# A change to a kernel

A Trainium2 kernel in raw Bass. Each change is traced through the code before it is run; then its result is given, and at the end why.

## The inputs

From the reference program:

~~~python
D_MODEL = 1024
BATCH = 1
SEQ = 128
DEPTH = 2
DEC_BATCH = 1
DEC_SEQ = 256
PAST_LEN = 128
GRID_W = 64
N_MIXERS = 2
N_RWKV_LAYERS = (DEPTH + 1) // 2
N_NA_LAYERS = DEPTH // 2
HEAD_DIM = 64
N_HEADS = D_MODEL // HEAD_DIM
DECAY_LORA = 64
ICLR_LORA = 64
GATE_LORA = 128
WIN_ROWS = 8
WIN_COLS = 16
N_GROUPS = 4
EXPERTS_PER_GROUP = 4
N_EXPERTS = N_GROUPS * EXPERTS_PER_GROUP
TOP_K_IN_GROUP = 2
D_EXPERT = 256
N_MOD = 6
NORM_EPS = 1e-6
GN_EPS = 64e-5
ATTN_BLOCK = 128
kernel_name = 'bidir_rwkv7_natten_hmoe_step'
~~~

The reference program's inputs, by name, type and shape:

~~~text
x_prompt: float32 [1, 128, 1024]
x_sample: float32 [1, 256, 1024]
c: float32 [1, 1024]
state_rwkv: float32 [1, 1, 2, 16, 64, 64]
cache_na_k: float32 [1, 1, 128, 16, 64]
cache_na_v: float32 [1, 1, 128, 16, 64]
c_ctx: float32 [1024]
norm_mix: float32 [2, 1024]
norm_ffn: float32 [2, 1024]
ada_w: float32 [2, 1024, 6144]
ada_b: float32 [2, 6144]
rwkv_mu: float32 [1, 6, 1024]
rwkv_w_r: float32 [1, 1024, 1024]
rwkv_w_k: float32 [1, 1024, 1024]
rwkv_w_v: float32 [1, 1024, 1024]
rwkv_w_o: float32 [1, 1024, 1024]
rwkv_w0: float32 [1, 2, 1024]
rwkv_w1: float32 [1, 2, 1024, 64]
rwkv_w2: float32 [1, 2, 64, 1024]
rwkv_a0: float32 [1, 2, 1024]
rwkv_a1: float32 [1, 2, 1024, 64]
rwkv_a2: float32 [1, 2, 64, 1024]
rwkv_g1: float32 [1, 1024, 128]
rwkv_g2: float32 [1, 128, 1024]
rwkv_k_k: float32 [1, 1024]
rwkv_k_a: float32 [1, 1024]
rwkv_r_k: float32 [1, 16, 64]
rwkv_lnx_g: float32 [1, 1024]
rwkv_lnx_b: float32 [1, 1024]
na_w_qkv: float32 [1, 1024, 3072]
na_w_o: float32 [1, 1024, 1024]
na_rpb: float32 [1, 16, 15, 31]
moe_w_grp: float32 [2, 1024, 4]
moe_b_grp: float32 [2, 4]
moe_w_exp: float32 [2, 1024, 16]
moe_b_exp: float32 [2, 16]
moe_w1: float32 [2, 16, 1024, 256]
moe_w3: float32 [2, 16, 1024, 256]
moe_w2: float32 [2, 16, 256, 1024]
final_norm: float32 [1024]
~~~

## The kernel

This version passes the check below. Parts that the changes do not touch are left out, as marked.

~~~python
from contextlib import ExitStack
import numpy as np
import concourse.bass as bass
from concourse import mybir
F32 = mybir.dt.float32
BF16 = mybir.dt.bfloat16
I32 = mybir.dt.int32
ALU = mybir.AluOpType
ACT = mybir.ActivationFunctionType
AX = mybir.AxisListType
P = 128
D = 1024
DC = D // P
CTX, LAT = 128, 256
T = CTX + LAT
NT = T // P
H, HD = 16, 64
NS = 6
PIECE = 2048
NE, DE = 16, 256
OVER = 2 * T // (P + 1)
BLOCKS = NE + OVER
# ... lines 23 to 26 left out
GRID, ROWS = 64, LAT // 64
# ... lines 28 to 33 left out
S_Y, S_PF, S_PB, S_AF, S_AB, S_R, S_K, S_V, S_NKK = range(9)
NSLAB = 9
def constants():
# ... lines 37 to 66 left out
    col = np.arange(GRID)
# ... lines 68 to 82 left out
        self.slab = sb("slab", [P, NSLAB, SLAB])
        self.ring = sb("ring", [P, NS, PIECE])
        self.ws = sb("ws", [P, 9984])
        self.ident = sb("ident", [P, P])
# ... lines 87 to 102 left out
        self.psum = ctx.enter_context(nc.psum_tensor("psum", [P, 8, 512], F32))
# ... lines 104 to 128 left out
    def whole(src, parts=DC):
# ... lines 130 to 170 left out
def load_piece(k, eng, n, first=0):
    if n >= len(k.plan) or k.plan[n] is None:
        return
    slot, before = n % NS, n - NS
# ... lines 175 to 179 left out
    for dst, src in k.plan[n](slot):
# ... lines 181 to 192 left out
def phase_inputs(k):
# ... lines 194 to 197 left out
    rows = [k.ws[0:n, 128 * i:128 * i + 128] for i, n in enumerate((128, 48, 96))]
# ... lines 199 to 266 left out
def phase_ada(k, layer):
    nc = k.nc
    first = k.taken
    k.taken += 24
    multiplied, copied, turned, added = (k.sem(f"ada{layer}_{n}") for n in ("multiplied", "copied", "turned", "added"))
    rows = k.ws[0:2, 0:48 * P]
    acc = k.psum[:, NS, 0:96]
    @k.block()
    def _(block):
# ... lines 276 to 308 left out
        def _(dve):
            dve.wait_ge(turned, 1)
            bias = k.vec[:, V_ADAB + 48 * layer:V_ADAB + 48 * layer + 48]
            nc.vector.tensor_tensor(k.mod[:], acc.rearrange("p (j s) -> p j s", s=2),
                                    bias.unsqueeze(2).to_broadcast([P, 48, 2]), ALU.add).then_inc(added, 1)
def phase_norm(k, name, x_slab, h_slab, tmp_slab, v_gain, mod_at):
# ... lines 315 to 323 left out
    def _(block):
        @block.scalar
        def _(act):
# ... lines 327 to 330 left out
            if mod_at is not None:
                for c in range(4, DC):
                    act.wait_ge(scaled, c - 3)
                    for s, (t0, t1) in enumerate(((0, CTX), (CTX, T))):
                        nc.scalar.activation(h[:, c, t0:t1], tmp[:, c, t0:t1], ACT.Identity,
                                             bias=k.mod[:, mod_at + c, s:s + 1], scale=gs[:, c, s:s + 1]).then_inc(out_act, 1)
# ... lines 337 to 365 left out
def phase_rwkv_project(k):
    nc = k.nc
    first = k.taken
# ... lines 369 to 374 left out
    r3, k3, v3 = k.act3(S_R), k.act3(S_K), k.tok3(S_V)
# ... lines 376 to 460 left out
def phase_rwkv_rates(k):
    nc = k.nc
    first = k.taken
# ... lines 464 to 472 left out
    norm2, norm, inverse = (k.ws[0:H, 2200 + T * i:2200 + T * i + T] for i in range(3))
    mid = [k.ws[:, 3356 + 24 * d:3356 + 24 * d + 24] for d in range(2)]
    state = k.ws[0:HD, 3410:3410 + 2 * D]
    k3, kk, sq = k.act3(S_K), k.act3(S_NKK), k.act3(S_AF)
# ... lines 477 to 480 left out
    def _(block):
        @block.tensor
        def _(pe):
            w = take_piece(k, pe, first)
            def outer(i, src):
                for d in range(2):
                    rows = slice(HD * d, HD * d + HD)
                    for c in range(DC):
                        o = 16 * i + 8 * d + c
                        if c >= 3:
                            pe.wait_ge(z_read, o - 2)
                        elif i:
                            pe.wait_ge(z_read, 8 * (2 * i + d - 1))
                        nc.tensor.matmul(z_bank(d, c), w[rows, D * i + c * P:D * i + c * P + P], src[rows, :],
                                         start=True, stop=True).then_inc(z_done, 1)
# ... lines 496 to 523 left out
        def _(act):
# ... lines 525 to 536 left out
            for d in range(2):
                dst = k.act3((S_AF, S_AB)[d])
                for c in range(DC):
                    act.wait_ge(z_done, 16 + 8 * d + c + 1)
                    nc.scalar.activation(dst[:, c, :], z_bank(d, c), ACT.Sigmoid,
                                         bias=k.vec[:, V_A0 + 8 * d + c:V_A0 + 8 * d + c + 1]).then_inc(z_read, 1)
# ... lines 543 to 581 left out
def phase_scan(k):
# ... lines 583 to 587 left out
    exp_ok, staged, rate_ok, ar_ok, tmp_ok, kb_ok = (pair(n) for n in ("exp_ok", "staged", "rate_ok", "ar_ok", "tmp_ok", "kb_ok"))
    a_done, a_ok, t_done, t_ok, x_done, x_ok, xt_done, xt_ok = (
        pair(n) for n in ("a_done", "a_ok", "t_done", "t_ok", "x_done", "x_ok", "xt_done", "xt_ok"))
    x_init, r_done, r_ok, u_done, u_ok, y_done, y_ok = (
        pair(n) for n in ("x_init", "r_done", "r_ok", "u_done", "u_ok", "y_done", "y_ok"))
    khat_ok, kt_done, kt_ok, s_done, s_copied, s_out, s_step, s_ok = (
# ... lines 594 to 599 left out
        n, after = TILE[step][d], TILE[min(step + 1, 2)][d]
# ... lines 601 to 636 left out
    def _(block):
        @block.tensor
        def _(pe):
            for step in range(3):
                with pe.Fori(0, 2) as half:
                    for odd in range(2):
                        q = 2 * half + odd
                        for d, b in enumerate(D2):
# ... lines 645 to 647 left out
                            for g in range(2):
                                for e in range(2):
                                    rows = slice(64 * e, 64 * e + 64)
# ... lines 651 to 686 left out
                        for d, b in enumerate(D2):
                            pe.wait_ge(staged[d], at(step, q, 2, 2))
                            pe.wait_ge(xt_ok[d], at(step, q, NL, NL))
                            for u in range(4):
                                e, c = u // 2, u % 2
                                rows = slice(64 * e, 64 * e + 64)
# ... lines 693 to 726 left out
                        for d, b in enumerate(D2):
                            if step < 2:
                                pe.wait_ge((s_copied, s_step)[step][d], (step + 1) * q + (step + 1))
                            for u in range(4):
                                e, c = u // 2, u % 2
                                rows = slice(64 * e, 64 * e + 64)
# ... lines 733 to 739 left out
        def _(act):
            def exps(d, q, n, odd):
# ... lines 742 to 744 left out
                ins = (exc, inc, inc) if d == 0 else (inc, exc, exc)
                for dst, src, sign in zip((ar[:, :, 0, :], ar[:, :, 1, :], kb[:, 0, :, :]), ins, (-1, -1, 1)):
                    nc.scalar.activation(dst, src, ACT.Exp, scale=DECAY * (sign if d == 0 else -sign)).then_inc(exp_ok[d], 1)
            for d in range(2):
                exps(d, 0, TILE[0][d], 0)
            for step in range(3):
                with act.Fori(0, 2) as half:
                    for odd in range(2):
# ... lines 753 to 756 left out
                        for l in range(NL):
                            for d, b in enumerate(D2):
                                act.wait_ge(xt_done[d], at(step, q, NL, l + 1))
                                if l == 0:
                                    nc.scalar.copy(b.xt, k.psum[:, b.bank + 2, :].rearrange("p (u t) -> p u t", u=4)).then_inc(xt_ok[d], 1)
# ... lines 762 to 764 left out
                        for d, b in enumerate(D2):
                            act.wait_ge(r_done[d], at(step, q, 1, 1))
                            nc.scalar.copy(b.r.rearrange("p (e c) n -> p e (c n)", e=2), k.psum[:, b.bank:b.bank + 2, 0:P]).then_inc(r_ok[d], 1)
                        if step < 2:
                            for d, b in enumerate(D2):
                                act.wait_ge(kt_done[d], at(step, q, 1, 1))
                                nc.scalar.copy(b.kt.rearrange("p g c f -> p (g c f)"), k.psum[:, b.bank + 3, :]).then_inc(kt_ok[d], 1)
                        for d, b in enumerate(D2):
                            act.wait_ge(u_done[d], at(step, q, 1, 1))
                            nc.scalar.copy(b.u.rearrange("p u n -> p (u n)"), k.psum[:, b.bank + 2, 0:256]).then_inc(u_ok[d], 1)
                        if step == 0:
                            for d, b in enumerate(D2):
                                act.wait_ge(s_done[d], at(step, q, 1, 1))
                                nc.scalar.copy(b.s_ctx[:, bass.ds(2 * q, 2), :].rearrange("p c n -> p (c n)"), k.psum[:, b.bank + 1, 0:P]).then_inc(s_copied[d], 1)
        @block.vector
        def _(dve):
            def scaled(d, q, n, odd, ahead, part):
# ... lines 782 to 785 left out
                if part == 0:
                    dve.wait_ge(exp_ok[d], 3 * ahead + 3)
                    nc.vector.tensor_tensor(ar[:, :, 0, :], ar[:, :, 0, :], nkk, ALU.mult).then_inc(ar_ok[d], 1)
                    nc.vector.tensor_tensor(ar[:, :, 1, :], ar[:, :, 1, :], r, ALU.mult).then_inc(ar_ok[d], 1)
                elif part == 1:
                    for c in range(2):
                        nc.vector.tensor_scalar(b.tmp[:, c, :], b.a[:, bass.ds(2 * q + c, 1), toks].squeeze(1),
                                                k.vec[:, bass.ds(2 * q + (V_KA + c), 1)], k.omka[:, bass.ds(2 * q + c, 1)],
                                                ALU.mult, ALU.add).then_inc(tmp_ok[d], 1)
                    dve.wait_ge(tmp_ok[d], 3 * ahead + 2)
                    nc.vector.tensor_tensor(b.tmp, b.tmp, key, ALU.mult).then_inc(tmp_ok[d], 1)
                else:
                    dve.wait_ge(rate_ok[d], ahead + 1)
                    nc.vector.scalar_tensor_tensor(kb[:, 1, :, :], b.rate, -1.0, kb[:, 0, :, :], ALU.mult, ALU.mult).then_inc(kb_ok[d], 1)
                    dve.wait_ge(tmp_ok[d], 3 * ahead + 3)
                    dve.wait_ge(kb_ok[d], 2 * ahead + 1)
# ... lines 802 to 808 left out
            for step in range(3):
                with dve.Fori(0, 2) as half:
                    for odd in range(2):
                        q = 2 * half + odd
                        for d, b in enumerate(D2):
                            for g, dst in enumerate((b.ak, b.ab)):
                                dve.wait_ge(a_done[d], at(step, q, 2, g + 1))
                                src = k.psum[:, b.bank + 2 * g:b.bank + 2 * g + 2, :].rearrange("p e (c g t) -> p (e c) g t", c=2, g=2)
                                dst = dst.rearrange("p e c g t -> p (e c) g t")
                                for part, cols in ((slice(0, P), b.late), (b.early, b.early)):
                                    mask = k.causal[part, d, :, cols].unsqueeze(1).to_broadcast([part.stop - part.start, 4, 2, 64])
                                    nc.vector.tensor_tensor(dst[part, :, :, cols], src[part, :, :, cols], mask, ALU.mult).then_inc(a_ok[d], 1)
                        for l in range(NL):
# ... lines 822 to 830 left out
                            for d, b in enumerate(D2):
# ... lines 832 to 840 left out
                                nc.vector.tensor_tensor(early, early, src, ALU.add).then_inc(x_ok[d], 1)
# ... lines 842 to 844 left out
                        if step == 1:
                            for d, b in enumerate(D2):
# ... lines 847 to 849 left out
                                dve.wait_ge(s_done[d], at(1, q, 1, 1))
                                nc.vector.tensor_tensor(b.s, b.s0, w_end, ALU.mult).then_inc(s_step[d], 1)
                                dve.wait_ge(s_step[d], 2 * q + 1)
                                nc.vector.tensor_tensor(b.s, b.s, k.psum[:, b.bank + 1, 0:P].rearrange("p (c n) -> p c n", c=2),
                                                        ALU.add).then_inc(s_step[d], 1)
                                dve.wait_ge(s_step[d], 2 * q + 2)
                                nc.vector.tensor_tensor(k.s0t[:, d, bass.ds(2 * q, 2), :], b.s, w_mid, ALU.mult).then_inc(s_ok[d], 1)
                        for d, b in enumerate(D2):
# ... lines 858 to 861 left out
                            for e in range(2):
                                rows = slice(64 * e, 64 * e + 64)
# ... lines 864 to 867 left out
                                else:
                                    nc.vector.tensor_tensor(y, y, src, ALU.add).then_inc(y_ok[d], 1)
        @block.gpsimd
        def _(pool):
# ... lines 872 to 878 left out
            for step in range(3):
                with pool.Fori(0, 2) as half:
                    for odd in range(2):
# ... lines 882 to 886 left out
                        for d, b in enumerate(D2):
                            n = TILE[step][d]
                            nc.gpsimd.tensor_copy(b.v.rearrange("p c e n -> p (c e n)"),
                                                  k.tok3(S_V)[:, n, bass.ds(256 * q, 256)]).then_inc(staged[d], 1)
                            if step == 2:
                                pool.wait_ge(s_ok[d], 4)
                            nc.gpsimd.tensor_copy(b.s0, k.s0t[:, d, bass.ds(2 * q, 2), :]).then_inc(staged[d], 1)
                        if step < 2:
                            for d, b in enumerate(D2):
# ... lines 896 to 898 left out
                                for g in range(2):
                                    nc.gpsimd.tensor_tensor(b.kbs[odd][:, g, :, :], b.kbs[odd][:, g, :, :], w_end, ALU.mult).then_inc(khat_ok[d], 1)
# ... lines 901 to 904 left out
        def _(sp):
            new = k.a["new_state"][0, 0]
            with sp.Fori(0, 4) as q:
                for d, b in enumerate(D2):
                    sp.wait_ge(s_copied[d], q + 1)
                    dst = new[d][bass.ds(4 * q, 4)]
                    for e in range(2):
                        sp.dma_start(dst.rearrange("(c e) i j -> e i c j", e=2)[e],
                                     b.s_ctx[64 * e:64 * e + 64, bass.ds(2 * q, 2), :]).then_inc(s_out[d], 16)
            for d in range(2):
                sp.wait_ge(s_out[d], 128)
def residual(k, dve, x, c, acc, gate_at, sem):
    for s, (t0, t1) in enumerate(((0, CTX), (CTX, T))):
        k.nc.vector.scalar_tensor_tensor(x[:, c, t0:t1], acc[:, t0:t1], k.mod[:, gate_at + c, s:s + 1], x[:, c, t0:t1],
                                         ALU.mult, ALU.add).then_inc(sem, 1)
def phase_rwkv_out(k):
    nc = k.nc
    first = k.taken
# ... lines 923 to 926 left out
    (block_in, cast_in, x_in, rates_sum, bonus_a, bonus_b, bonus_t, mean_done, less_mean, y_squared, var_done, var_eps, var_root,
     rstd_ok, bonus_done, bonus_read, vt_done, bonus_ok, rs_done, y_scaled, y_affine, y_bonus, g_done, y_gated, x_turned, x_read,
     o_done, o_read, omka2_ok) = (k.sem("post_" + n) for n in names)
# ... lines 930 to 934 left out
    af, ab, r3, k3, v3, xt, x = (k.act3(S_AF), k.act3(S_AB), k.act3(S_R), k.act3(S_K), k.tok3(S_V), k.tok3(S_NKK), k.act3(S_AB))
    @k.block()
    def _(block):
        @block.tensor
        def _(pe):
# ... lines 940 to 981 left out
            for o in range(DC):
# ... lines 983 to 992 left out
                last.then_inc(o_done, 1)
                k.used[first + 1 + o // 2] = (o_done, o + 1)
        @block.sync
        def _(sp):
# ... lines 997 to 999 left out
            sp.dma_start(k.ws[0:H, 1160:1160 + D], k.a["c_headcast"]).then_inc(cast_in, 16)
            prefetch(k, sp, first, first + 9)
        @block.gpsimd
        def _(pool):
            for g in range(4):
                nc.gpsimd.tensor_tensor(tb[:, 2 * g:2 * g + 2, :], af[:, 2 * g:2 * g + 2, :], ab[:, 2 * g:2 * g + 2, :], ALU.add).then_inc(rates_sum, 1)
        @block.scalar
        def _(act):
            for c in range(DC):
# ... lines 1009 to 1012 left out
                nc.scalar.copy(af[:, c, :], k.psum[:, 3 + c % 2, 0:T]).then_inc(bonus_read, 1)
            act.wait_ge(var_eps, 1)
            nc.scalar.activation(root, var, ACT.Sqrt).then_inc(var_root, 1)
            for c in range(DC):
                act.wait_ge(x_turned, c + 1)
                nc.scalar.copy(x[:, c, :], k.psum[:, 3 + c % 2, 0:T]).then_inc(x_read, 1)
# ... lines 1019 to 1023 left out
        def _(dve):
            nc.vector.tensor_scalar(omka2, k.omka[:], 2.0, None, ALU.mult).then_inc(omka2_ok, 1)
            dve.wait_ge(omka2_ok, 1)
            for c in range(DC):
                dve.wait_ge(mean_done, c + 1)
                nc.vector.scalar_tensor_tensor(y[:, c, :], k.psum[:, c % 2, 0:T], -1.0 / HD, y[:, c, :], ALU.mult, ALU.add).then_inc(less_mean, 1)
                dve.wait_ge(rates_sum, c // 2 + 1)
                nc.vector.tensor_scalar(tb[:, c, :], tb[:, c, :], k.vec[:, V_KA + c:V_KA + c + 1], omka2[:, c:c + 1],
                                        ALU.mult, ALU.add).then_inc(bonus_a, 1)
                dve.wait_ge(bonus_a, c + 1)
                nc.vector.tensor_tensor(tb[:, c, :], tb[:, c, :], k3[:, c, :], ALU.mult).then_inc(bonus_b, 1)
# ... lines 1035 to 1042 left out
            nc.vector.tensor_scalar(var, k.psum[0:H, 2, 0:T], 1.0 / HD, GN_EPS, ALU.mult, ALU.add).then_inc(var_eps, 1)
            dve.wait_ge(var_root, 1)
            nc.vector.reciprocal(rstd, root).then_inc(rstd_ok, 1)
            for c in range(DC + 1):
# ... lines 1047 to 1049 left out
                if c:
                    b = c - 1
                    dve.wait_ge(y_affine, b + 1)
                    nc.vector.tensor_tensor(y[:, b, :], y[:, b, :], af[:, b, :], ALU.add).then_inc(y_bonus, 1)
# ... lines 1054 to 1057 left out
            for o in range(DC):
                dve.wait_ge(o_done, o + 1)
                residual(k, dve, x, o, k.psum[:, 5 + o % 2, 0:T], 16, o_read)
def phase_router(k, layer, h_slab):
# ... lines 1062 to 1066 left out
    h, rows = k.act3(h_slab), k.tok3(S_R)
    w = k.ws[:, 0:DC * 20].rearrange("p (c n) -> p c n", c=DC)
    bias, order = k.ws[:, 160:180], k.ws[:, 180:192].rearrange("p (n j) -> p n j", n=NT)
    count = k.ws[:, 1024:1024 + P]
    token = k.ws[:, 1024 + P:1024 + P + NT]
    at = [192]
# ... lines 1073 to 1083 left out
    at[0] = 1200
# ... lines 1085 to 1094 left out
    def _(block):
        @block.sync
        def _(sp):
            for n, lo, hi in (("grp", 0, 4), ("exp", 4, 20)):
                sp.dma_start(w[:, :, lo:hi], a["moe_w_" + n][layer].rearrange("(c p) n -> p c n", p=P)).then_inc(w_in, 16)
                sp.dma_start(bias[:, lo:hi], a["moe_b_" + n][layer].partition_broadcast(P)).then_inc(b_in, 16)
            sp.dma_start(k.ws[:, 180:192], a["c_order"]).then_inc(b_in, 16)
            sp.dma_start(k.ws[:, 1024:1024 + P + NT], a["c_count"]).then_inc(b_in, 16)
            for n in range(NT):
                sp.wait_ge(rows_read, 2 * n + 2)
                sp.dma_start(a["h_rows"][P * n:P * n + P, :], rows[:, n, :]).then_inc(rows_out, 16)
# ... lines 1106 to 1134 left out
        def _(act):
            for i in range(2 * NT):
                act.wait_ge(rows_turned, i + 1)
                nc.scalar.copy(rows[:, i // 2, 512 * (i % 2):512 * (i % 2) + 512], k.psum[:, 3 + i % 4, :]).then_inc(rows_read, 1)
            act.wait_ge(step, 3)
            nc.scalar.activation(gexp, rel, ACT.Exp).then_inc(exps, 1)
            act.wait_ge(step, SECOND)
            nc.scalar.activation(e2, m2, ACT.Exp).then_inc(exps, 1)
# ... lines 1143 to 1146 left out
        def _(dve):
            n = [0]
            def then(ins):
                n[0] += 1
                ins.then_inc(step, 1)
# ... lines 1152 to 1179 left out
            nc.vector.tensor_tensor(both.rearrange("p (n e) -> p n e", n=NT), pick[:, 0], pick[:, 1], ALU.add).then_inc(chosen, 1)
# ... lines 1181 to 1186 left out
            total = k.psum[:, 7, 3 * NE:4 * NE]
            then(nc.vector.tensor_scalar(over, total, float(P) + 0.5, None, ALU.is_ge))
            then(nc.vector.tensor_scalar(over_at, total, 2.0 * P + 0.5, None, ALU.is_ge))
            then(nc.vector.tensor_tensor(over, over, over_at, ALU.add))
            then(nc.vector.tensor_tensor_scan(over_sum, over, over, 0.0, ALU.add, ALU.max))
# ... lines 1192 to 1194 left out
            then(nc.vector.tensor_reduce(found, flags, AX.X, ALU.add))
            then(nc.vector.tensor_scalar(k.overflow_expert[:], found, -1.0, None, ALU.add))
# ... lines 1197 to 1199 left out
            then(nc.vector.tensor_tensor(high, high, part, ALU.add))
            then(nc.vector.scalar_tensor_tensor(pos, high, -float(P), rank, ALU.mult, ALU.add))
            then(nc.vector.tensor_scalar(over_sum, over_at, NE - 1.0, None, ALU.add))
            then(nc.vector.tensor_tensor(over_sum, over_sum, count[:, 0:NE], ALU.subtract))
            then(nc.vector.tensor_tensor(blk, high, over_sum.unsqueeze(1).to_broadcast([P, NT, NE]), ALU.add))
            then(nc.vector.tensor_tensor(blk, blk, part, ALU.mult))
            then(nc.vector.tensor_tensor(blk, blk, count[:, 0:NE].unsqueeze(1).to_broadcast([P, NT, NE]), ALU.add))
            for src, dst in ((pos, pos_f), (blk, blk_f)):
                for i in range(2):
                    then(nc.vector.tensor_tensor(part, pick[:, i], src, ALU.mult))
                    then(nc.vector.tensor_reduce(dst[:, i], part, AX.X, ALU.add))
            pf, bf = pos_f.rearrange("p k n -> p (k n)"), blk_f.rearrange("p k n -> p (k n)")
            then(nc.vector.tensor_tensor(in_blk, count[:, 0:BLOCKS].unsqueeze(1).to_broadcast([P, 2 * NT, BLOCKS]),
                                         bf.unsqueeze(2).to_broadcast([P, 2 * NT, BLOCKS]), ALU.is_equal))
            for i in range(2):
                both_n = in_blk[:, NT * i:NT * i + NT, :]
                ins = nc.vector.tensor_tensor(both_n, both_n, token.unsqueeze(2).to_broadcast([P, NT, BLOCKS]), ALU.mult)
                if i:
                    ins.then_inc(placed, 1)
                else:
                    then(ins)
            nc.vector.tensor_tensor(in_pos, count.unsqueeze(1).to_broadcast([P, 2 * NT, P]),
                                    pf.unsqueeze(2).to_broadcast([P, 2 * NT, P]), ALU.is_equal).then_inc(placed, 1)
            then(nc.vector.scalar_tensor_tensor(slot_f.rearrange("p k n -> p (k n)"), bf, float(P), pf, ALU.mult, ALU.add))
            then(nc.vector.tensor_copy(k.slots[:], slot_f.rearrange("p k n -> p (k n)")))
            dve.wait_ge(listed, 1)
            then(nc.vector.tensor_copy(k.block_tokens[:], k.psum[:, 0, 0:BLOCKS]))
SECOND = 17
WEIGHT_AT = 1184
def phase_moe(k, layer):
    nc, a = k.nc, k.a
    first = k.taken
    k.taken += 66
    names = ("gathered0", "gathered1", "y_out0", "y_out1", "turned", "turn_read", "h_done", "silu_ok", "hid_ok", "y_done", "y_half0", "y_half1")
    gathered0, gathered1, y_out0, y_out1, turned, turn_read, h_done, silu_ok, hid_ok, y_done, y_half0, y_half1 = (
        k.sem(f"moe{layer}_{n}") for n in names)
    gathered, y_out = (gathered0, gathered1), (y_out0, y_out1)
    rows = [k.slab[:, S_R, D * i:D * i + D] for i in range(2)]
    cols_ = [k.slab[:, S_PF, D * i:D * i + D].rearrange("p (c s) -> p c s", c=DC) for i in range(2)]
    ys = [k.slab[:, S_PB, D * i:D * i + D] for i in range(2)]
    silu = [k.ws[:, 2048 + 256 * i:2304 + 256 * i].rearrange("p (f s) -> p f s", f=2) for i in range(2)]
    hid = [k.ws[:, 3072 + 256 * i:3328 + 256 * i].rearrange("p (f s) -> p f s", f=2) for i in range(2)]
    def w1_at(b):
        return 3 * b - 1 if b else 0
    def w3_at(b):
# ... lines 1245 to 1251 stand in the diff
        def _(pe):
            def arrived(i, place):
                pe.wait_ge(k.ring_in[place % NS], i * 16 + k.arrival[first + place])
                return k.ring[:, place % NS, :]
            def turn(i, b):
                pe.wait_ge(gathered[b % 2], 16 * i + 16 * (b // 2 + 1))
                if b:
                    pe.wait_ge(turn_read, 4 * i + 2 * b)
                for c in range(DC):
                    last = nc.tensor.transpose(k.psum[:, c // 4, P * (c % 4):P * (c % 4) + P],
                                               rows[b % 2][:, P * c:P * c + P], k.ident[:])
                last.then_inc(turned, 1)
            def inner(i, b):
                w1, w3 = piece_cols(arrived(i, w1_at(b))), piece_cols(arrived(i, w3_at(b)))
                pe.wait_ge(turn_read, 4 * i + (2 * b + 2))
                if b >= 2:
                    pe.wait_ge(hid_ok, 2 * i + (b - 1))
                for j, w in enumerate((w1, w3)):
                    for f in range(2):
                        for c in range(DC):
                            last = nc.tensor.matmul(k.psum[:, 2 + b % 2, P * (2 * j + f):P * (2 * j + f) + P],
                                                    w[:, c, P * f:P * f + P], cols_[b % 2][:, c, :], start=c == 0, stop=c == DC - 1)
                last.then_inc(h_done, 1)
            def outer(i, b):
                w2 = arrived(i, w2_at(b)).rearrange("p (f n) -> p f n", f=2)
                pe.wait_ge(hid_ok, 2 * i + (b + 1))
                if b >= 2:
                    pe.wait_ge(y_half0, 2 * i + (b - 1))
                    pe.wait_ge(y_half1, 2 * i + (b - 1))
                for half in range(2):
                    for f in range(2):
                        last = nc.tensor.matmul(k.psum[:, 4 + 2 * (b % 2) + half, :], hid[b % 2][:, f, :],
                                                w2[:, f, 512 * half:512 * half + 512], start=f == 0, stop=f == 1)
                last.then_inc(y_done, 1)
            turn(0, 0)
            inner(0, 0)
            turn(0, 1)
# ... lines 1289 to 1301 stand in the diff
            for b in range(BLOCKS):
                k.used[first + w1_at(b)] = k.used[first + w3_at(b)] = (h_done, b + 1)
                k.used[first + w2_at(b)] = (y_done, b + 1)
        @block.sync
        def _(sp):
            k.overflow = [sp.value_load(k.overflow_expert[0:1, j:j + 1], min_val=0, max_val=NE - 1) for j in range(OVER)]
            body = [(6, "moe_w3", 2, [(h_done, 1)]), (7, "moe_w2", 1, [(h_done, 1), (y_done, 0)]),
                    (8, "moe_w1", 3, [(h_done, 2)]), (9, "moe_w3", 3, [(h_done, 2)]),
                    (10, "moe_w2", 2, [(y_done, 1)]), (11, "moe_w1", 4, [(h_done, 3)])]
            with sp.Fori(0, 6) as i:
                for place, name, e, waits in body:
# ... lines 1313 to 1315 left out
                    src = a[name][layer][bass.ds(2 * i + e, 1)].rearrange("e r n -> (e r) n").rearrange("(c p) n -> p c n", p=P)
                    dst = k.ring[:, place % NS, :].rearrange("p (c n) -> p c n", c=2 if name == "moe_w2" else DC)
                    sp.dma_start(dst, src).then_inc(k.ring_in[place % NS], 16)
            prefetch(k, sp, first + 36, first + 66)
        @block.gpsimd
        def _(pool):
            def put(b):
                pool.wait_ge(y_half0, b + 1)
                pool.wait_ge(y_half1, b + 1)
                pool.dma_start(a["y_rows"][P * b:P * b + P, :], ys[b % 2]).then_inc(y_out[b % 2], 16)
            for b in range(BLOCKS):
                if b >= 2:
# ... lines 1328 to 1337 stand in the diff
        def _(act):
            def turn_out(i, b):
                act.wait_ge(turned, 2 * i + (b + 1))
                if b >= 2:
                    act.wait_ge(h_done, 2 * i + (b - 1))
                for g in range(2):
                    nc.scalar.copy(cols_[b % 2][:, 4 * g:4 * g + 4, :], k.psum[:, g, :].rearrange("p (c s) -> p c s", c=4)).then_inc(turn_read, 1)
            def gate(i, b):
                act.wait_ge(h_done, 2 * i + (b + 1))
                if b >= 2:
                    act.wait_ge(hid_ok, 2 * i + (b - 1))
                nc.scalar.activation(silu[b % 2], k.psum[:, 2 + b % 2, 0:2 * P].rearrange("p (f s) -> p f s", f=2),
                                     ACT.Silu).then_inc(silu_ok, 1)
            def store(i, b):
                act.wait_ge(y_done, 2 * i + (b + 1))
                if b >= 2:
                    act.wait_ge(y_out[b % 2], 16 * i + 16 * (b // 2))
                nc.scalar.copy(ys[b % 2][:, 0:512], k.psum[:, 4 + 2 * (b % 2), :]).then_inc(y_half0, 1)
            turn_out(0, 0)
            gate(0, 0)
            turn_out(0, 1)
# ... lines 1359 to 1371 stand in the diff
        @block.vector
        def _(dve):
            def hidden(i, b):
                dve.wait_ge(silu_ok, 2 * i + (b + 1))
                if b >= 2:
                    dve.wait_ge(y_done, 2 * i + (b - 1))
                nc.vector.tensor_tensor(hid[b % 2], silu[b % 2], k.psum[:, 2 + b % 2, 2 * P:4 * P].rearrange("p (f s) -> p f s", f=2),
                                        ALU.mult).then_inc(hid_ok, 1)
            def store(i, b):
                dve.wait_ge(y_done, 2 * i + (b + 1))
                if b >= 2:
                    dve.wait_ge(y_out[b % 2], 16 * i + 16 * (b // 2))
                nc.vector.tensor_copy(ys[b % 2][:, 512:D], k.psum[:, 5 + 2 * (b % 2), :]).then_inc(y_half1, 1)
# ... lines 1385 to 1395 stand in the diff
def phase_moe_out(k, layer, x_slab):
    nc, a = k.nc, k.a
    fetched = [k.sem(f"moe{layer}_fetched{n}") for n in range(NT)]
    weighed, summed, y_turned, x_added = (k.sem(f"moe{layer}_{n}") for n in ("weighed", "summed", "y_turned", "x_added"))
    got = [k.tok3(S_R), k.tok3(S_PF)]
    x = k.act3(x_slab)
    weight = k.ws[:, WEIGHT_AT:WEIGHT_AT + 2 * NT].rearrange("p (k n) -> p k n", k=2)
    @k.block()
    def _(block):
        @block.gpsimd
        def _(pool):
            for n in range(NT):
                for i in range(2):
                    nc.gpsimd.indirect_dma_start(got[i][:, n, :], None, a["y_rows"],
                                                 bass.IndirectOffsetOnAxis(ap=k.slots[:, NT * i + n:NT * i + n + 1], axis=0)).then_inc(fetched[n], 16)
        @block.tensor
        def _(pe):
            for n in range(NT):
                pe.wait_ge(summed, n + 1)
                for c in range(DC):
                    last = nc.tensor.transpose(k.psum[:, c, P * n:P * n + P], got[1][:, n, P * c:P * c + P], k.ident[:])
# ... lines 1417 to 1419 left out
        def _(dve):
            for n in range(NT):
# ... lines 1422 to 1424 left out
                nc.vector.scalar_tensor_tensor(got[1][:, n, :], got[1][:, n, :], weight[:, 1, n:n + 1], got[0][:, n, :],
                                               ALU.mult, ALU.add).then_inc(summed, 1)
# ... lines 1427 to 1429 left out
def phase_qkv(k):
    nc, a = k.nc, k.a
    first = k.taken
# ... lines 1433 to 1438 left out
    h, q3, k3, v3 = k.act3(S_Y), k.act3(S_PF), k.act3(S_PB), k.tok3(S_V)
    new_k = k.ws[:, 0:D]
    pad = k.ws[0:H, 1024:1024 + 15 * P].rearrange("h (r n) -> h r n", r=15)
    cap = k.ws[:, 3000:3064]
    MID = GRID - WIN_C
    slabs = k.slab[:, S_R:S_K + 1, :].rearrange("p s n -> p (s n)")
    bias = slabs[:, 0:H * 6 * GRID].rearrange("p (h e n) -> p h e n", h=H, e=6)
    k_tok, v_tok = k.slab[:, S_NKK, 0:D], k.slab[:, S_NKK, D:2 * D]
    kc = k.slab[:, S_NKK, 2 * D:3 * D].rearrange("p (c t) -> p c t", c=DC)
# ... lines 1448 to 1450 left out
    def _(block):
        @block.tensor
        def _(pe):
            o = 0
            for j in range(12):
# ... lines 1456 to 1467 left out
                if j == 8:
                    pe.wait_ge(read_out, 16)
                    for c in range(DC):
                        last = nc.tensor.transpose(k.psum[:, 6 + c // 4, P * (c % 4):P * (c % 4) + P], k3[:, c, 0:CTX], k.ident[:])
# ... lines 1472 to 1474 left out
            for c in range(DC):
                last = nc.tensor.transpose(k.psum[:, 6 + c // 4, P * (c % 4):P * (c % 4) + P], k_tok[:, P * c:P * c + P], k.ident[:])
            last.then_inc(kc_done, 1)
        @block.sync
        def _(sp):
# ... lines 1480 to 1485 left out
            sp.dma_start(a["new_v"][0, 0].rearrange("t h d -> t (h d)"), v3[:, 0, :]).then_inc(stored, 16)
            sp.wait_ge(stored, 32)
        @block.scalar
        def _(act):
# ... lines 1490 to 1495 left out
            for half in range(2):
                for e in range(6):
                    row = e + 5 - half
                    src = bass.AP(tensor=a["scratch"].tensor, offset=row * P, ap=[[1, GRID], [15 * P, H], [1, GRID]])
                    act.dma_start(bias[64 * half:64 * half + 64, :, e, :], src).then_inc(bias_in, 16)
            for o in range(28):
                act.wait_ge(proj, o + 1)
                if o < 8:
                    nc.scalar.mul(q3[:, o, CTX:T].rearrange("p (r n) -> p r n", n=GRID),
                                  bank(o)[:, CTX:T].rearrange("p (r n) -> p r n", n=GRID)[:, :, ::-1], HD ** -0.5).then_inc(q_lat, 1)
                    nc.scalar.mul(q3[:, o, 0:CTX], bank(o)[:, 0:CTX], HD ** -0.5).then_inc(read_out, 1)
                elif o < 16:
                    nc.scalar.copy(k3[:, o - 8, :], bank(o)[:, 0:T]).then_inc(read_out, 1)
                else:
                    j, n = divmod(o - 16, NT)
                    nc.scalar.copy(v3[:, n, 256 * j:256 * j + 256], bank(o)[:, 0:256]).then_inc(read_out, 1)
        @block.vector
        def _(dve):
            nc.vector.memset(k.ws[0:H, 1024:1024 + 15 * P], 0.0).then_inc(padded, 1)
# ... lines 1515 to 1518 left out
            for g in range(4):
                part = bias[:, 4 * g:4 * g + 4].rearrange("p h e n -> p (h e) n")
                nc.vector.tensor_tensor(part, part, cap.unsqueeze(1).to_broadcast([P, 24, GRID]), ALU.min).then_inc(capped, 1)
            dve.wait_ge(kc_done, 1)
            nc.vector.tensor_copy(kc.rearrange("p c t -> p (c t)").rearrange("p (b n) -> p b n", b=2), k.psum[:, 6:8, :]).then_inc(kc_ok, 1)
def phase_attention(k):
    nc = k.nc
    staged, s_done, s_ok, m_ok, e_ok, pt_done, pt_ok, o_done, r_ok, o_ok = (
        k.sem("att_" + n) for n in ("staged", "s_done", "s_ok", "m_ok", "e_ok", "pt_done", "pt_ok", "o_done", "r_ok", "o_ok"))
    q3, k3, v3, o3 = k.act3(S_PF), k.act3(S_PB), k.tok3(S_V), k.tok3(S_AF)
    slabs = k.slab[:, S_R:S_K + 1, :].rearrange("p s n -> p (s n)")
# ... lines 1530 to 1624 stand in the diff
    k.taken += 6
    o_turned, o_read, done, added = (k.sem("na_out_" + n) for n in ("turned", "read", "done", "added"))
    o3, ot, x = k.tok3(S_AF), k.act3(S_Y), k.act3(S_AB)
    @k.block()
    def _(block):
        @block.tensor
        def _(pe):
            for c in range(DC):
                if c >= 4:
                    pe.wait_ge(o_read, 2 * (c - 3))
                for n in range(NT):
                    last = nc.tensor.transpose(k.psum[:, c % 4, P * n:P * n + P], o3[:, n, P * c:P * c + P], k.ident[:])
# ... lines 1637 to 1652 left out
        def _(act):
            for c in range(DC):
                act.wait_ge(o_turned, c + 1)
                nc.scalar.copy(ot[:, c, 0:CTX], k.psum[:, c % 4, 0:CTX]).then_inc(o_read, 1)
                nc.scalar.copy(ot[:, c, CTX:T].rearrange("p (r n) -> p r n", n=GRID),
                               k.psum[:, c % 4, CTX:T].rearrange("p (r n) -> p r n", n=GRID)[:, :, ::-1]).then_inc(o_read, 1)
# ... lines 1659 to 1663 left out
def phase_store(k, y_slab, out_slab):
    nc = k.nc
    turned, read_out, stored = (k.sem("store_" + n) for n in ("turned", "read", "stored"))
    y, out = k.act3(y_slab), k.tok3(out_slab)
    @k.block()
    def _(block):
        @block.tensor
        def _(pe):
            for n in range(NT):
                for g in range(2):
                    for c in range(4):
                        last = nc.tensor.transpose(k.psum[:, 2 * n + g, P * c:P * c + P], y[:, 4 * g + c, P * n:P * n + P], k.ident[:])
                    last.then_inc(turned, 1)
        @block.vector
        def _(dve):
            for n in range(NT):
                for g in range(2):
                    dve.wait_ge(turned, 2 * n + g + 1)
                    nc.vector.tensor_copy(out[:, n, 512 * g:512 * g + 512], k.psum[:, 2 * n + g, :]).then_inc(read_out, 1)
        @block.sync
        def _(sp):
            for n in range(NT):
                sp.wait_ge(read_out, 2 * n + 2)
                dst = k.a["y_prompt"][0] if n == 0 else k.a["y_sample"][0, P * (n - 1):P * n, :]
                sp.dma_start(dst, out[:, n, :]).then_inc(stored, 16)
# ... lines 1689 to 1744 left out
~~~

## The check

Each version is built for the chip and then run in the instruction-level simulator with its race detector on. The run must end, and the outputs must be finite and agree with the reference within bounds. A version can fail by a data race, a semaphore race, a deadlock, NaN or inf, wrong values, a read of memory that it has not written, or a refusal by the build. The simulator fills memory that was never written with NaN and refuses most reads of bytes that still belong to an earlier tile. The race detector takes semaphore waits and drains, with what follows from them, as order. Queue order serves between TensorE's matmuls and transposes, except in the row-tile case below; on another engine it does not order a compute instruction's write after an earlier compute instruction's read, whatever the distance. It also counts as data races, when nothing orders them, two engines on one PSUM bank and 32-partition quadrant, reads included; two matmuls from different row tiles of one tiling mode into one bank and quadrant; and two Pool instructions in which different Q7 cores both read or both write the same 16 partitions, the cores being counted from each operand's start partition. A wait on an engine's compute instruction covers its earlier compute instructions. Most reads of SBUF or PSUM bytes last written under another tensor's name are refused, padding included.

## Change 1, to the kernel above

~~~diff
--- before.py
+++ after.py
@@ -1245,7 +1245,7 @@
         return 3 * b if b else 1
     def w2_at(b):
         return 3 * b + 4 if b < BLOCKS - 1 else 3 * BLOCKS - 1
-    LOOPS = (BLOCKS - 3) // 2
+    LOOPS = (BLOCKS - 5) // 2
     @k.block()
     def _(block):
         @block.tensor
@@ -1289,13 +1289,19 @@
             inner(0, 1)
             turn(0, 2)
             outer(0, 0)
+            inner(0, 2)
+            turn(0, 3)
+            outer(0, 1)
             with pe.Fori(0, LOOPS) as i:
-                inner(i, 2)
-                turn(i, 3)
-                outer(i, 1)
                 inner(i, 3)
                 turn(i, 4)
                 outer(i, 2)
+                inner(i, 4)
+                turn(i, 5)
+                outer(i, 3)
+            inner(0, BLOCKS - 2)
+            turn(0, BLOCKS - 1)
+            outer(0, BLOCKS - 3)
             inner(0, BLOCKS - 1)
             outer(0, BLOCKS - 2)
             outer(0, BLOCKS - 1)
@@ -1328,10 +1334,10 @@
                     pool.wait_ge(turned, b - 1)
                 nc.gpsimd.indirect_dma_start(rows[b % 2], None, a["h_rows"],
                                              bass.IndirectOffsetOnAxis(ap=k.block_tokens[:, b:b + 1], axis=0)).then_inc(gathered[b % 2], 16)
-                if b >= 2:
-                    put(b - 2)
-            put(BLOCKS - 2)
-            put(BLOCKS - 1)
+                if b >= 4:
+                    put(b - 4)
+            for b in range(BLOCKS - 4, BLOCKS):
+                put(b)
             pool.wait_ge(y_out0, 16 * ((BLOCKS + 1) // 2))
             pool.wait_ge(y_out1, 16 * (BLOCKS // 2))
         @block.scalar
@@ -1359,13 +1365,19 @@
             gate(0, 1)
             turn_out(0, 2)
             store(0, 0)
+            gate(0, 2)
+            turn_out(0, 3)
+            store(0, 1)
             with act.Fori(0, LOOPS) as i:
-                gate(i, 2)
-                turn_out(i, 3)
-                store(i, 1)
                 gate(i, 3)
                 turn_out(i, 4)
                 store(i, 2)
+                gate(i, 4)
+                turn_out(i, 5)
+                store(i, 3)
+            gate(0, BLOCKS - 2)
+            turn_out(0, BLOCKS - 1)
+            store(0, BLOCKS - 3)
             gate(0, BLOCKS - 1)
             store(0, BLOCKS - 2)
             store(0, BLOCKS - 1)
@@ -1385,11 +1397,15 @@
             hidden(0, 0)
             hidden(0, 1)
             store(0, 0)
+            hidden(0, 2)
+            store(0, 1)
             with dve.Fori(0, LOOPS) as i:
-                hidden(i, 2)
-                store(i, 1)
                 hidden(i, 3)
                 store(i, 2)
+                hidden(i, 4)
+                store(i, 3)
+            hidden(0, BLOCKS - 2)
+            store(0, BLOCKS - 3)
             hidden(0, BLOCKS - 1)
             store(0, BLOCKS - 2)
             store(0, BLOCKS - 1)
@@ -1530,95 +1546,127 @@
     bias = slabs[:, 0:H * 6 * GRID].rearrange("p (h n) -> p h n", h=H)
     v_ctx = k.slab[:, S_NKK, D:2 * D]
     kc = k.slab[:, S_NKK, 2 * D:3 * D].rearrange("p (c t) -> p c t", c=DC)
-    qs, ks, kcs = k.ws[:, 0:T], k.ws[:, T:2 * T], k.ws[:, 2 * T:2 * T + P]
     LK = LAT + CTX
     UNITS = [(e, n) for n in (1, 2, 0) for e in range(2)]
+    PASSES = H // 2
+    sets = [[k.ws[:, at + lo:at + hi] for lo, hi in ((0, T), (T, 2 * T), (2 * T, 2 * T + P))] for at in (0, 6600)]
     probs = [k.ws[:, 1024 + LK * i:1024 + LK * i + (LK if n else CTX)] for i, (e, n) in enumerate(UNITS)]
     turned = [k.ws[:, 4096 + LK * i:4096 + LK * i + (LK if n else CTX)] for i, (e, n) in enumerate(UNITS)]
     neg_max, total, inverse = (k.ws[:, 8000 + 8 * i:8006 + 8 * i] for i in range(3))
-    def score_bank(i):
-        return k.psum[:, i, :]
+    def passes(eng, one):
+        one(0, 0, first=True)
+        with eng.Fori(0, PASSES // 2 - 1) as half:
+            for odd in (1, 0):
+                one(2 * half + (2 - odd), odd)
+        one(PASSES - 1, 1, last=True)
+    def ahead(c, i):
+        return (c, i + 3) if i < 3 else (c + 1, i - 3)
     @k.block()
     def _(block):
-        def values(pe, c, i):
-            e, n = UNITS[i]
-            pe.wait_ge(pt_ok, 6 * c + (i + 1))
-            out = k.psum[:, i, 448:512]
-            col = 64 * e
-            if n:
-                src = [v3[:, 1, bass.ds(P * c + col, 64)], v3[:, 2, bass.ds(P * c + col, 64)], v_ctx[:, bass.ds(P * c + col, 64)]]
-            else:
-                src = [v3[:, 0, bass.ds(P * c + col, 64)]]
-            for j, v in enumerate(src):
-                last = nc.tensor.matmul(out, turned[i][:, P * j:P * j + P], v, start=j == 0, stop=j == len(src) - 1)
-            last.then_inc(o_done, 1)
-        def turn(act, c, i):
-            act.wait_ge(pt_done, 6 * c + (i + 1))
-            nc.scalar.copy(turned[i], k.psum[:, 6 + i % 2, 0:LK if UNITS[i][1] else CTX]).then_inc(pt_ok, 1)
         @block.tensor
         def _(pe):
-            with pe.Fori(0, H // 2) as c:
-                pe.wait_ge(staged, 3 * c + 3)
+            def scores(c, odd, i):
+                e, n = UNITS[i]
+                qs, ks, kcs = sets[odd]
+                rows = slice(64 * e, 64 * e + 64)
+                if i == 0:
+                    pe.wait_ge(staged, 3 * c + 3)
+                q, out = qs[rows, P * n:P * n + P], k.psum[:, i, :]
+                if n:
+                    nc.tensor.matmul(out[:, 0:LAT], q, ks[rows, CTX:T], start=True, stop=True)
+                    nc.tensor.matmul(out[:, LAT:LK], q, kcs[rows, :], start=True, stop=True).then_inc(s_done, 1)
+                else:
+                    nc.tensor.matmul(out[:, 0:CTX], q, ks[rows, 0:CTX], start=True, stop=True).then_inc(s_done, 1)
+            def values(c, i):
+                e, n = UNITS[i]
+                pe.wait_ge(pt_ok, 6 * c + (i + 1))
+                out = k.psum[:, i, 448:512]
+                tiles = [v3[:, 1], v3[:, 2], v_ctx] if n else [v3[:, 0]]
+                for j, v in enumerate(tiles):
+                    last = nc.tensor.matmul(out, turned[i][:, P * j:P * j + P], v[:, bass.ds(P * c + 64 * e, 64)],
+                                            start=j == 0, stop=j == len(tiles) - 1)
+                last.then_inc(o_done, 1)
+            def one(c, odd, first=False, last=False):
                 for i, (e, n) in enumerate(UNITS):
-                    rows = slice(64 * e, 64 * e + 64)
-                    pe.wait_ge(o_ok, 6 * c)
-                    q = qs[rows, P * n:P * n + P]
-                    if n:
-                        nc.tensor.matmul(score_bank(i)[:, 0:LAT], q, ks[rows, CTX:T], start=True, stop=True)
-                        nc.tensor.matmul(score_bank(i)[:, LAT:LK], q, kcs[rows, :], start=True, stop=True).then_inc(s_done, 1)
-                    else:
-                        nc.tensor.matmul(score_bank(i)[:, 0:CTX], q, ks[rows, 0:CTX], start=True, stop=True).then_inc(s_done, 1)
-                for i, (e, n) in enumerate(UNITS):
-                    tiles = 3 if n else 1
                     pe.wait_ge(e_ok, 6 * c + (i + 1))
-                    pe.wait_ge(pt_ok, 6 * c + max(i - 1, 0))
-                    for j in range(tiles):
-                        last = nc.tensor.transpose(k.psum[:, 6 + i % 2, P * j:P * j + P], probs[i][:, P * j:P * j + P], k.ident[:])
-                    last.then_inc(pt_done, 1)
+                    if not first or i >= 2:
+                        pe.wait_ge(pt_ok, 6 * c + (i - 1))
+                    for j in range(3 if n else 1):
+                        ins = nc.tensor.transpose(k.psum[:, 6 + i % 2, P * j:P * j + P], probs[i][:, P * j:P * j + P], k.ident[:])
+                    ins.then_inc(pt_done, 1)
                     if i:
-                        values(pe, c, i - 1)
-                values(pe, c, 5)
+                        values(c, i - 1)
+                    elif not first:
+                        values(c - 1, 5)
+                    if i >= 3:
+                        pe.wait_ge(o_ok, 6 * c + (i - 2))
+                    if i < 3 or not last:
+                        scores(ahead(c, i)[0], odd if i < 3 else 1 - odd, ahead(c, i)[1])
+                if last:
+                    values(c, 5)
+            for i in range(3):
+                scores(0, 0, i)
+            passes(pe, one)
         @block.gpsimd
         def _(pool):
-            with pool.Fori(0, H // 2) as c:
-                pool.wait_ge(s_done, 6 * c)
-                for dst, src in ((qs, q3), (ks, k3), (kcs, kc)):
+            def stage(c, odd):
+                for dst, src in zip(sets[odd], (q3, k3, kc)):
                     nc.gpsimd.tensor_copy(dst, src[:, bass.ds(c, 1), :].squeeze(1)).then_inc(staged, 1)
+            stage(0, 0)
+            stage(1, 1)
+            with pool.Fori(0, PASSES // 2 - 1) as half:
+                for odd in range(2):
+                    pool.wait_ge(s_done, 12 * half + (6 * odd + 6))
+                    stage(2 * half + (2 + odd), odd)
         @block.scalar
         def _(act):
-            with act.Fori(0, H // 2) as c:
+            def exponents(c, i):
+                act.wait_ge(m_ok, 6 * c + (i + 1))
+                src = probs[i] if UNITS[i][1] else k.psum[:, i, 0:CTX]
+                nc.scalar.activation(probs[i], src, ACT.Exp, bias=neg_max[:, i:i + 1], accum_out=total[:, i:i + 1]).then_inc(e_ok, 1)
+            def one(c, odd, first=False, last=False):
                 for i, (e, n) in enumerate(UNITS):
-                    act.wait_ge(m_ok, 6 * c + (i + 1))
-                    src = probs[i] if n else score_bank(i)[:, 0:CTX]
-                    if not n:
-                        act.wait_ge(pt_done, 6 * c)
-                    nc.scalar.activation(probs[i], src, ACT.Exp, bias=neg_max[:, i:i + 1], accum_out=total[:, i:i + 1]).then_inc(e_ok, 1)
-                    if i:
-                        turn(act, c, i - 1)
-                turn(act, c, 5)
+                    act.wait_ge(pt_done, 6 * c + (i + 1))
+                    nc.scalar.copy(turned[i], k.psum[:, 6 + i % 2, 0:LK if n else CTX]).then_inc(pt_ok, 1)
+                    if i < 3 or not last:
+                        exponents(*ahead(c, i))
+            for i in range(3):
+                exponents(0, i)
+            passes(act, one)
         @block.vector
         def _(dve):
-            with dve.Fori(0, H // 2) as c:
-                for i, (e, n) in enumerate(UNITS):
-                    dve.wait_ge(s_done, 6 * c + (i + 1))
-                    if n:
-                        lo = GRID * (2 - 2 * (n - 1))
-                        nc.vector.tensor_tensor(probs[i][:, 0:LAT], score_bank(i)[:, 0:LAT],
-                                                bias[:, bass.ds(2 * c + e, 1), lo:lo + LAT].squeeze(1), ALU.add).then_inc(s_ok, 1)
-                        nc.vector.tensor_copy(probs[i][:, LAT:LK], score_bank(i)[:, LAT:LK]).then_inc(s_ok, 1)
-                        dve.wait_ge(s_ok, 8 * c + (2 * i + 2))
-                        src = probs[i]
-                    else:
-                        src = score_bank(i)[:, 0:CTX]
-                    nc.vector.tensor_reduce(neg_max[:, i:i + 1], src, AX.X, ALU.max, negate=True).then_inc(m_ok, 1)
-                for i, (e, n) in enumerate(UNITS):
+            def maxima(c, i):
+                e, n = UNITS[i]
+                src = k.psum[:, i, :]
+                dve.wait_ge(s_done, 6 * c + (i + 1))
+                if n:
+                    lo = GRID * (2 - 2 * (n - 1))
+                    nc.vector.tensor_tensor(probs[i][:, 0:LAT], src[:, 0:LAT],
+                                            bias[:, bass.ds(2 * c + e, 1), lo:lo + LAT].squeeze(1), ALU.add).then_inc(s_ok, 1)
+                    nc.vector.tensor_copy(probs[i][:, LAT:LK], src[:, LAT:LK]).then_inc(s_ok, 1)
+                    dve.wait_ge(s_ok, 8 * c + (2 * i + 2))
+                nc.vector.tensor_reduce(neg_max[:, i:i + 1], probs[i] if n else src[:, 0:CTX], AX.X, ALU.max, negate=True).then_inc(m_ok, 1)
+            def normalise(c, i):
+                e, n = UNITS[i]
+                dve.wait_ge(o_done, 6 * c + (i + 1))
+                dve.wait_ge(r_ok, 6 * c + (i + 1))
+                nc.vector.tensor_scalar(o3[:, n, bass.ds(P * c + 64 * e, 64)], k.psum[:, i, 448:512], inverse[:, i:i + 1],
+                                        None, ALU.mult).then_inc(o_ok, 1)
+            def one(c, odd, first=False, last=False):
+                for i in range(len(UNITS)):
+                    if i:
+                        normalise(c, i - 1)
+                    elif not first:
+                        normalise(c - 1, 5)
                     dve.wait_ge(e_ok, 6 * c + (i + 1))
                     nc.vector.reciprocal(inverse[:, i:i + 1], total[:, i:i + 1]).then_inc(r_ok, 1)
-                for i, (e, n) in enumerate(UNITS):
-                    dve.wait_ge(o_done, 6 * c + (i + 1))
-                    dve.wait_ge(r_ok, 6 * c + (i + 1))
-                    nc.vector.tensor_scalar(o3[:, n, bass.ds(P * c + 64 * e, 64)], k.psum[:, i, 448:512], inverse[:, i:i + 1],
-                                            None, ALU.mult).then_inc(o_ok, 1)
+                    if i < 3 or not last:
+                        maxima(*ahead(c, i))
+                if last:
+                    normalise(c, 5)
+            for i in range(3):
+                maxima(0, i)
+            passes(dve, one)
 def phase_na_out(k):
     nc = k.nc
     first = k.taken
~~~

### Trace

1. Hunks in order.
 - `LOOPS`: `BLOCKS` is 16 + 768//129 = 21, so `LOOPS` goes from 9 to 8.
 - MoE TensorE: block 2 is peeled before the loop and block 19 after it; ring slots, PSUM banks 0-7, `turned`, `h_done`, `y_done`.
 - MoE pool: `put` lags by 4 instead of 2; `ys`, `y_out`.
 - MoE ACT and DVE: same peeling; `cols_`, `silu`, `hid`, `ys`.
 - Attention: `sets` doubles the staged q/k/kc in `ws` (0..896, 6600..7496); `passes` and `ahead` software-pipeline eight passes over banks 0-5 (scores and values) and 6-7 (turns), with `staged`, `s_done`, `m_ok`, `e_ok`, `pt_*`, `o_*`, `r_ok`.

2. MoE coverage. TensorE, i=0: inner 3, turn 4, outer 2, inner 4, turn 5, outer 3. At i=7: inner 17, turn 18, outer 16, inner 18, turn 19, outer 17. Tail: inner 19, turn 20, outer 18, inner 20, outer 19, outer 20. ACT and DVE run the same blocks. Each block occurs once.

3. MoE loop waits. `turn(i, 5)` waits `gathered[1]` at 16i+48; the real block 5+2i needs 16(3+i), equal. `inner(i, 4)` reads places 11 and 12, `outer(i, 3)` place 13; one trip is two blocks, six pieces, one per slot, so the slot holds and the count rises 16. The code that fills `k.arrival` is left out; places 5..10 and 59..62 were indexed before `block.sync` is traced, so it does not depend on that tracing. `turn_out(i, 4)` at i=7 is block 18: `h_done` 2*7+3=17, which is b-1.

4. Is `ys` protected with the later put? `store(i, 2)` waits `y_out[0]` at 16i+16 and `store(i, 3)` waits `y_out[1]` at 16i+16; blocks 2+2i and 3+2i each need 1+i earlier puts of their parity. With block 1 peeled, no loop store skips `if b >= 2`. That closes it on both ACT and DVE. A put waits both halves, whose stores waited the previous put of that parity, so one DMA per `y_out` is in flight.

5. Does the lag deadlock? store(2) needs put(0), issued in pool trip 4 after gather 4, which needs `turned` 3, that is turn(2). That precedes outer(0). In general store(b) needs put(b-2) at trip b+2, gated by turn(b), already done; the puts ahead of it need older stores. Trips 4..20 issue puts 0..16, the tail 17..20; the final counts are 11 and 10 puts. No cycle.

6. Attention passes. One(0,0), then half 0..2 gives (1,odd 1),(2,0),(3,1),(4,0),(5,1),(6,0), then (7,1). Scores go in order c:0..5, so `s_done` for (c,i) is 6c+i+1. `odd if i < 3 else 1 - odd` matches the parity of the pass scored.

7. Staging. Pass c+2 is written when `s_done` reaches 12*half+6*odd+6 = 6(c+1): all reads of that set are done. Scores(c,0) wait `staged` 3c+3. Ranges: probs 1024..3328, turned 4096..6400, second set 6600..7496, statistics from 8000. No overlap.

8. Are scores safe over a bank that DVE still normalises? For i>=3, scores(c+1,i-3) waits `o_ok` 6c+i-2, exactly normalise(c,i-3). For i<3, scores(c,i+3) has no `o_ok` wait, yet bank i+3 was read by normalise(c-1,i+3). Follow position 0: before the scores, `values(c - 1, 5)` waits `pt_ok` 6c. That ACT copy follows exponents(c,1) on ACT, which waited `m_ok` 6c+2; DVE's maxima(c,1) comes after normalise(c-1,3) at position 4. Covered. Position 1: values(c,0) waits copy(c,0), after exponents(c,2), whose maxima follows normalise(c-1,4). Covered. Position 2: values(c,1) waits copy(c,1), after exponents(c,3), whose maxima follows normalise(c-1,5). Covered.

9. Other uses of banks 0-5. Values(c,i) waits copy(c,i), thereby exponents and maxima of that unit, so neither ACT nor DVE is still reading the bank. Normalise waits `o_done`. Bank i always takes scores from row tile e = i%2, so no bank mixes row tiles; values lie between scores with semaphore chains both ways. The Trainium skill's PSUM page says a `first_mm` clears bits over the whole bank; each score is one complete matmul and the three value matmuls are adjacent, so no open group is cut.

10. Banks 6-7: transpose (c,i) waits `pt_ok` 6c+i-1, the copy of unit i-2. At c>=1, i=0 it is 6c-1, unit (c-1,4), bank 6; i=1 gives 6c, unit 5, bank 7. The first pass skips only i<2. Right.

11. SBUF reuse.
 - `probs[i]`: maxima(c+1,i) waits `s_done`, issued on TensorE after transpose(c,i). Units 4 and 5 are written by ACT, which waits `m_ok` behind the same `s_done`; the removed `pt_done` wait is replaced.
 - `turned[i]`: copy(c+1,i) waits transpose(c+1,i), after values(c,i).
 - `neg_max`: the `s_done` chain includes `e_ok`(c,i).
 - `total`: exponents(c+1,i) waits `m_ok`, on DVE after reciprocal(c,i).
 - `inverse`: a same-engine write after read on DVE needs more than queue order. Reciprocal(c+1,i) waits `e_ok`, whose ACT instruction waited maxima(c+1,i), later on DVE than normalise(c,i): positions i+3 against i+1 for i<3; for 3, 4, 5, the next pass's 0, 1, 2 against 4, 5 and next 0. Covered.
 - `s_ok`: two per unit for i<4, 8 per pass, in order; 8c+2i+2 holds.

12. Attention deadlock, middle pass. TensorE position 0 scores unit 3 after values(c-1,5); DVE position 0 needs that `o_done`, then maxima 3; ACT position 0 then exponents 3; TensorE position 2's values(c,1) needs ACT position 1, behind exponents 3. Position 3 wants `o_ok` 6c+1: DVE position 1, fed by values(c,0) from position 1. Position 5's values(c,4) needs ACT position 4, behind exponents(c+1,0), fed by scores at position 3. Next position 0 needs exponents(c+1,1), from position 4. Each need points to earlier TensorE work. The last pass issues no further scores, maxima or exponents, and ends with values and normalise of unit 5.

13. Legality: `v3[:, 1]` drops a dimension as `pick[:, 0]` does, then takes a dynamic column slice. `c - 1` on a loop expression is the one form the printed code does not already use; how the builder lowers it is not shown. Operand kinds and engines stay the same, and Pool touches only SBUF.

14. Weighing: no fault found. The riskiest access is scores(c,i+3) into a bank without its own `o_ok` wait; `pe.wait_ge(pt_ok, 6 * c + (i + 1))` in `values` closes it through ACT's `m_ok` wait. The forecast is a pass, with a small residue for expression lowering and omitted lines.

Verdict before the run: it passes the check (chance of passing: 88 in 100).

### Result

The version passed the check.

## Why change 1 passed

A near version failed with a data race:

~~~text
RaceCondition: Single-core race (core 0)
WRITE(slab) without proper synchronization with prior op READ(slab) that updates moe0_y_out1 to 16, but this WRITE only waited on moe0_y_out1 >= 0 since its last clear or decrement (114 increments before that are not counted). The prior op is SDMA packets on SWDGE queue 0 (qPoolDynamic) engines 0,1,2,3,4,5,6,7,8,9,10,11,12,13,14,15 (#7 on engine 0).
[cut]
~~~

From that version to this one:

~~~diff
--- before.py
+++ after.py
@@ -1246,5 +1246,5 @@
     def w2_at(b):
         return 3 * b + 4 if b < BLOCKS - 1 else 3 * BLOCKS - 1
-    LOOPS = (BLOCKS - 3) // 2
+    LOOPS = (BLOCKS - 5) // 2
     @k.block()
     def _(block):
@@ -1290,11 +1290,17 @@
             turn(0, 2)
             outer(0, 0)
+            inner(0, 2)
+            turn(0, 3)
+            outer(0, 1)
             with pe.Fori(0, LOOPS) as i:
-                inner(i, 2)
-                turn(i, 3)
-                outer(i, 1)
                 inner(i, 3)
                 turn(i, 4)
                 outer(i, 2)
+                inner(i, 4)
+                turn(i, 5)
+                outer(i, 3)
+            inner(0, BLOCKS - 2)
+            turn(0, BLOCKS - 1)
+            outer(0, BLOCKS - 3)
             inner(0, BLOCKS - 1)
             outer(0, BLOCKS - 2)
@@ -1360,11 +1366,17 @@
             turn_out(0, 2)
             store(0, 0)
+            gate(0, 2)
+            turn_out(0, 3)
+            store(0, 1)
             with act.Fori(0, LOOPS) as i:
-                gate(i, 2)
-                turn_out(i, 3)
-                store(i, 1)
                 gate(i, 3)
                 turn_out(i, 4)
                 store(i, 2)
+                gate(i, 4)
+                turn_out(i, 5)
+                store(i, 3)
+            gate(0, BLOCKS - 2)
+            turn_out(0, BLOCKS - 1)
+            store(0, BLOCKS - 3)
             gate(0, BLOCKS - 1)
             store(0, BLOCKS - 2)
@@ -1386,9 +1398,13 @@
             hidden(0, 1)
             store(0, 0)
+            hidden(0, 2)
+            store(0, 1)
             with dve.Fori(0, LOOPS) as i:
-                hidden(i, 2)
-                store(i, 1)
                 hidden(i, 3)
                 store(i, 2)
+                hidden(i, 4)
+                store(i, 3)
+            hidden(0, BLOCKS - 2)
+            store(0, BLOCKS - 3)
             hidden(0, BLOCKS - 1)
             store(0, BLOCKS - 2)
~~~

The easiest place to break is `ys[1]`, because `put` now trails the gathers by four blocks. A Python `if b >= 2` decides whether `store` waits for `y_out`, so the literal block number fixes the wait for every trip. The near version already has the late put but still loops over `store(i, 1)`. Block 3 is `store(1, 1)`, so it carries no `y_out` wait. The message fits: a read that "updates moe0_y_out1 to 16" is `put(1)`, and the slab write had waited for 0. The write is likely block 3's half on ACT or DVE; the message does not name it.

In the old passing kernel `put(1)` was issued in trip 3, before gather 5. `turn(1, 3)` waits for gather 5 and precedes the `outer(1, 1)` that feeds block 3's store. The Trainium skill's DMA page says a later descriptor's completion on one queue of one SDMA engine guarantees that earlier ones there finished reading, which likely was the cover. With a lag of four, `put(1)` follows gather 5, and that cover is gone.

This version peels block 1 and loops over `store(i, 2)` and `store(i, 3)`. Both run `act.wait_ge(y_out[b % 2], 16 * i + 16 * (b // 2))` or its DVE twin. Block 3 waits for 16, exactly `put(1)`.

On a chip. No chip run of this version is shown, and a pass in the simulator leaves that open.

The trace in hindsight. The forecast was right. Step 4 decided it: "With block 1 peeled, no loop store skips `if b >= 2`" is the line the near version lacks. The closing step nevertheless ranked the attention score banks as riskiest.

Step 7: "probs 1024..3328, turned 4096..6400" is false. Units 4 and 5 have width `CTX`, so the ends are 3072 and 6144; the absence of overlap stands.

Step 12: "The last pass issues no further scores, maxima or exponents" is false. `if i < 3 or not last` still issues units 3, 4 and 5 of pass 7 at positions 0 to 2.

Step 3 rested on left-out lines: its list omits the newly used places 11 to 13 and 56 to 58. The pass settles those arrivals in the simulator, and the lowering of `c - 1` that step 13 left open.

To carry over. When a DMA that reads a buffer is issued later than before on its queue, recheck every writer of that buffer that has no wait on the DMA's own semaphore, including loop bodies whose wait a Python test on a literal block number drops for all trips.
